# A change to a kernel

A Trainium2 kernel in Tile. Each change is traced through the code before it is run; then its result is given, and at the end why.

## The inputs

From the reference program:

~~~python
D_MODEL = 1024
BATCH = 1
SEQ = 256
DEPTH = 2
CHUNK = 64
Q_BLOCK = 128
N_MIXERS = 2
N_RET_LAYERS = (DEPTH + 1) // 2
N_DIFF_LAYERS = DEPTH // 2
MIX_WIDTH = D_MODEL
MEM_LEN = 256
MEM_HEADS = 4
MEM_HEAD_DIM = 64
MEM_WIDTH = MEM_HEADS * MEM_HEAD_DIM
MAIN_WIDTH = MIX_WIDTH - MEM_WIDTH
RET_HEADS = 6
RET_V_DIM = MAIN_WIDTH // RET_HEADS
RET_QK_DIM = RET_V_DIM // 2
DIFF_HEADS = 6
DIFF_HEAD_DIM = MAIN_WIDTH // (2 * DIFF_HEADS)
DIFF_V_DIM = 2 * DIFF_HEAD_DIM
IN_WIDTH = 3 * MAIN_WIDTH + MEM_WIDTH
FFN_DIM = -(-8 * D_MODEL // (3 * 256)) * 256
EPS = 1e-6
DEPTH_2 = 1
N_MEM = 256
GDN_HEAD_DIM = 128
GDN_WIDTH = D_MODEL
GDN_HEADS = GDN_WIDTH // GDN_HEAD_DIM
CONV_WIDTH = 4
GLA_HEADS = 4
GLA_KEY_WIDTH = D_MODEL // 2
GLA_VAL_WIDTH = D_MODEL
GLA_KEY_DIM = GLA_KEY_WIDTH // GLA_HEADS
GLA_VAL_DIM = GLA_VAL_WIDTH // GLA_HEADS
GLA_GATE_RANK = 16
GLA_GATE_TAU = 16.0
XATTN_HEADS = 4
XATTN_HEAD_DIM = D_MODEL // XATTN_HEADS
D_FF = 4 * D_MODEL
NORM_EPS = 1e-6
def setup_inputs(seed=0):
    out = dict(first_inputs(seed))
    for name, value in second_inputs(seed + 1).items():
        if name != "x":
            out[name + "_2"] = value
    return out
def setup_inputs(seed=0):
    import zlib
    import numpy as np
    out = dict(_drawn_inputs(seed))
    spreads = {}
    factors = {'mem_norm_w': 8.0,
     'mem_q_norm_w': 8.0,
     'mem_k_norm_w': 8.0,
     'ret_gn_w': 3.988,
     'diff_q_norm_w': 5.066,
     'diff_k_norm_w': 5.361,
     'diff_lambda_q2': 8.0,
     'diff_subln_w': 5.332,
     'norm_mix_g_2': 4.913,
     'gdn_norm_g_2': 8.0,
     'gla_b_gate_2': 6.62,
     'gla_norm_g_2': 8.0,
     'norm_xattn_g_2': 8.0,
     'norm_mem_g_2': 8.0,
     'norm_mlp_g_2': 16.616,
     'norm_final_g_2': 8.102}
    for name, (base, spread) in spreads.items():
        noise = np.random.default_rng([zlib.crc32(name.encode()), seed]).standard_normal(out[name].shape)
        drawn = base * np.exp(spread * noise) if base else spread * noise
        out[name] = __import__('jax').numpy.asarray(drawn.astype(out[name].dtype))
    for name, factor in factors.items():
        out[name] = (out[name] * factor).astype(out[name].dtype)
    return out
~~~

## The kernel

This version passes the check below. Parts that the changes do not touch are left out, as marked.

~~~python
import math
from contextlib import ExitStack
import numpy as np
import concourse.bass as bass
import concourse.tile as tile
from concourse import mybir
from concourse._compat import with_exitstack
F32 = mybir.dt.float32
F32R = mybir.dt.float32r
U32 = mybir.dt.uint32
AF = mybir.ActivationFunctionType
ALU = mybir.AluOpType
AX = mybir.AxisListType
PSUM = bass.MemoryType.PSUM
P = 128
D = 1024
S = 256
EPS = 1e-6
BIG = 1e30
# ... lines 20 to 31 left out
_COLS = {}
def _constants():
    parts = []
    at = 0
    def put(name, a):
        nonlocal at
        a = np.ascontiguousarray(a, np.float32).reshape(P, -1)
        _COLS[name] = (at, a.shape[1])
        at += a.shape[1]
        parts.append(a)
    i = np.arange(P)
    put('ident', np.eye(P))
    put('ones', np.ones((P, P)))
    put('tri', i[:, None] <= i[None, :])
    put('btri', (i[:, None] <= i[None, :]) & (i[:, None] // 64 == i[None, :] // 64))
    put('mneg', np.where(i[:, None] <= i[None, :], 0.0, -BIG))
    put('m1T', (i[:, None] + 1 == i[None, :]) & (i[:, None] % 2 == 0))
    for b in (1, 2, 4, 8, 16, 32, 64):
        c = np.arange(64)
        blk = c // b
        put(f'lv{b}', (i[:, None] // (2 * b) == blk[None, :]) & (i[:, None] % (2 * b) >= b))
    put('mhalf', np.full((P, 32), -0.5))
    s = np.arange(S)
    dist = np.abs(s[:, None] - s[None, :]).astype(np.float32)
    masked = s[None, :] // 64 > s[:, None] // 64
    md = np.where(masked, np.float32(BIG), dist)
    put('md0', md[:P, :P])
    put('md1', md[P:, :])
# ... lines 60 to 67 left out
class _Builder:
    def __init__(self, ctx, tc, aps, stages):
# ... lines 70 to 75 left out
        self.cp = ent("const", 1)
        self.sp = ent("stream", 4)
        self.wp = ent("work", 1)
        self.tp = ent("tiny", 1)
# ... lines 80 to 86 stand in the diff
    def big(self):
        return self.t('B', F32, (P, 1024))
    def tiny(self, w=8):
        self.n += 1
        return self.tp.tile([P, w], F32, tag="tiny" if w <= 8 else "tiny32", name=f"tiny{self.n}", bufs=40 if w <= 8 else 12)
    def psum(self, shape=(P, 512)):
        self.n += 1
        return self.ps.tile(list(shape), F32, tag="sm", name=f"ps{self.n}")
    def acc(self, shape=(P, 512)):
        self.n += 1
        return self.pa.tile(list(shape), F32, tag="acc", name=f"acc{self.n}")
    def c(self, name):
        o, w = _COLS[name]
        return self.const[:, o:o + w]
    def tt(self, out, a, b, op=ALU.mult, eng=None):
        (eng or self.nc.vector).tensor_tensor(out=out, in0=a, in1=b, op=op)
    def ts(self, out, a, s1, op0=ALU.mult, s2=None, op1=None, eng=None):
        k = {} if op1 is None else {'op1': op1}
        (eng or self.nc.vector).tensor_scalar(out=out, in0=a, scalar1=s1, scalar2=s2, op0=op0, **k)
    def stt(self, out, a, s, b, op0=ALU.mult, op1=ALU.mult):
        self.nc.vector.scalar_tensor_tensor(out=out, in0=a, scalar=s, in1=b, op0=op0, op1=op1)
    def act(self, out, in_, f, scale=1.0, bias=0.0, **k):
        self.nc.scalar.activation(out, in_, f, scale=scale, bias=bias, **k)
    def rsqrt(self, out, in_):
        n = in_.shape[-1]
        self.nc.gpsimd.tensor_tensor(out=out, in0=in_, in1=self.c('mhalf')[:, :n], op=ALU.pow)
    def mm(self, out, lhsT, rhs, start=True, stop=True):
        self.nc.tensor.matmul(out, lhsT, rhs, start=start, stop=stop, skip_group_check=True)
    def tr(self, out, in_):
        self.nc.tensor.transpose(out, in_, self.ident[:in_.shape[0], :in_.shape[0]])
    def split(self, ps, tag, cols=None):
        hi = self.t(tag, F32R, (P, 2, S))
        lo = self.t(tag, F32R, (P, 2, S))
        if cols is None:
            self.nc.scalar.copy(hi, ps)
            self.tt(lo, ps, hi.bitcast(F32), ALU.subtract)
        else:
            for a in range(2):
                self.act(hi[:, a, :], ps[:, a, :], AF.Copy, scale=cols[a])
                self.stt(lo[:, a, :], ps[:, a, :], cols[a], hi[:, a, :].bitcast(F32), ALU.mult, ALU.subtract)
        return [(hi[:, a, :], lo[:, a, :]) for a in range(2)]
    def transpose_pair(self, srcs):
        ps = self.psum((P, 2, S))
        for a in range(2):
            for t in range(2):
                self.tr(ps[:, a, t * P:(t + 1) * P], srcs[a][t])
        return ps
    def to_T(self, x, n, tag, cols=None):
        out = []
        for p in range(n // 2):
# ... lines 137 to 145 stand in the diff
            for c in range(2):
                j = self.t()
                self.act(j, xs[t][:, c * 512:(c + 1) * 512], AF.Square, accum_out=ssq[:, 2 * t + c:2 * t + c + 1])
        ms = self.tiny(2)
# ... lines 150 to 155 left out
    def unit(self, w, k0, nk, cols):
        nc = self.nc
        W = sum(b for _, b in cols)
        self.n += 1
        n = self.n
        raw = self.sp.tile([P, 2, 512], F32, tag="raw", name=f"raw{n}", bufs=4)
        o = 0
        for c0, wd in cols:
            nc.sync.dma_start(out=raw[:, :nk, o:o + wd],
                              in_=w[k0 * P:(k0 + nk) * P, c0:c0 + wd].rearrange("(k p) c -> p k c", p=P))
            o += wd
        hi = self.sp.tile([P, 2, 512], F32R, tag="hi", name=f"hi{n}", bufs=3)
        lo = self.sp.tile([P, 2, 512], F32R, tag="lo", name=f"lo{n}", bufs=3)
        nc.scalar.copy(hi[:, :nk, :W], raw[:, :nk, :W])
        self.lo_count += 1
# ... lines 171 to 190 stand in the diff
        accs = [self.acc((P, 2, S)) for _ in range(W // 256)]
        n = len(hT)
        for k0 in range(0, n, 2):
            hi, lo = self.unit(w, k0, 2, cols)
            for kk in range(2):
                xh, xl = hT[k0 + kk]
                for f in range(W // P):
                    s = slice(f * P, (f + 1) * P)
                    o = accs[f // 2][:, f % 2, :]
                    self.mm(o, hi[:, kk, s], xh, start=(k0 + kk == 0 and f % 2 == 0), stop=False)
                    self.mm(o, hi[:, kk, s], xl, start=False, stop=False)
                    self.mm(o, lo[:, kk, s], xh, start=False, stop=(k0 + kk == n - 1))
        return accs
    def col(self, name, i=0):
        return self.cols[:, self.colat[name] + i:self.colat[name] + i + 1]
# ... lines 206 to 220 stand in the diff
            n = ap.shape[0]
            nc.gpsimd.dma_start(out=rows[at:at + n, :ap.shape[1]], in_=ap)
            if ap.shape[1] == 64:
                nc.gpsimd.dma_start(out=rows[at:at + n, 64:], in_=ap)
# ... lines 225 to 236 stand in the diff
        put('mix', lay(a['norm_mix_g_2']))
        put('gdn', a['gdn_norm_g_2'])
        put('gla', lay(a['gla_norm_g_2']))
# ... lines 240 to 264 stand in the diff
                j = self.t()
                self.act(j, m[t][c], AF.Square, accum_out=ssq[:, 2 * t + c:2 * t + c + 1])
        ms = self.tiny(2)
        v = ssq[:, :4].rearrange("p (t c) -> p t c", c=2)
        self.tt(ms, v[:, :, 0], v[:, :, 1], ALU.add)
        self.ts(ms, ms, 1.0 / D, ALU.mult, EPS, ALU.add)
        r = self.tiny(2)
        self.rsqrt(r, ms)
# ... lines 273 to 279 stand in the diff
        self.act(sq[:, :nh * d], ps, AF.Square)
        ss = self.tiny(nh)
        self.nc.vector.tensor_reduce(out=ss, in_=sq[:, :nh * d].rearrange("p (h d) -> p h d", d=d),
# ... lines 283 to 287 left out
    def bc(self, r, d):
        return r.unsqueeze(2).to_broadcast([P, r.shape[-1], d])
    def h3(self, ap, d):
        return ap.rearrange("p (h d) -> p h d", d=d)
# ... lines 292 to 304 stand in the diff
        mx = self.tiny(2)
        self.nc.vector.tensor_reduce(out=mx, in_=ps, op=ALU.max, axis=AX.X)
# ... lines 307 to 318 stand in the diff
        z = [self.tiny(4) for _ in range(2)]
        pT = []
# ... lines 321 to 347 left out
        ps = self.transpose_pair([[om[:, t * S + a * P:t * S + (a + 1) * P] for t in range(2)] for a in range(2)])
        return self.split(ps, 'H')
    def add_x(self, accs, c, scale=None):
        for t in range(2):
            xs = self.x[t][:, c * 512:(c + 1) * 512]
            if scale is None:
# ... lines 354 to 371 stand in the diff
        self.ts(hr, r, 0.5)
        self.stt(rv, r, 64.0 ** -0.5, r)
        qk = []
        for cols in ([(0, 512)], [(512, 256)]):
# ... lines 376 to 391 left out
        a0 = self.proj(hT, w, [(768, 512)])
        for t in range(2):
            v[t][0] = self.t()
            self.act(v[t][0], a0[t], AF.Copy, scale=rv[:, t:t + 1])
        a1 = self.proj(hT, w, [(1280, 256), (2304, 256)])
# ... lines 397 to 403 stand in the diff
                o = self.psum()
                for hh in range(3):
                    h = hg * 3 + hh
# ... lines 407 to 424 left out
        for t in range(2):
            for hg in range(2):
                e = on[t, hg]
                for lo, hi, c in (((0, 3, 0),) if hg == 0 else ((3, 4, 0), (4, 6, 1))):
                    d = e[:, (lo - 3 * hg) * P:(hi - 3 * hg) * P]
                    base = lo * P - c * 512
                    self.tt(d, d, sg[t, c][:, base:base + (hi - lo) * P])
# ... lines 432 to 438 stand in the diff
        _, r = self.stats(self.x)
        wg, wd = self.a['w_gate_up'][l], self.a['w_down'][l]
        mid = []
        for c in range(11):
            a = self.proj(hT, wg, [(c * 256, 256), (FFN + c * 256, 256)])
            h = self.t()
            for t in range(2):
                s = self.t()
# ... lines 447 to 453 stand in the diff
        return self.to_T(lambda t, f: xs[t][:, f * P:(f + 1) * P], 8, 'H', lambda f: self.col(gname, off + f))
    def diff_layer(self):
        nc, w = self.nc, self.a['w_in'][1]
        hT = self.x_T2('attn', 8)
        ms, r = self.stats(self.x)
        epsms = self.tiny(2)
# ... lines 460 to 468 left out
        ls = self.tiny(2)
        nc.vector.tensor_reduce(out=ls, in_=p3, op=ALU.add, axis=AX.X)
        self.act(ls, ls, AF.Exp)
# ... lines 472 to 554 stand in the diff
                e = self.t()
# ... lines 556 to 562 stand in the diff
        ms, r = self.stats(self.x)
        hr, r2 = self.tiny(2), self.tiny(2)
        self.ts(hr, r, 0.5)
        self.tt(r2, r, r)
        ps = self.psum()
        for t in range(2):
# ... lines 569 to 602 stand in the diff
                self.stt(ga[t][c], ga[t][c], 1.0, y[t], ALU.add, ALU.mult)
        obT = self.to_T(lambda t, f: obn[t][f // 4][:, (f % 4) * P:(f % 4 + 1) * P], 8, 'H',
                        lambda f: self.col('gla', f % 2))
        for c in range(2):
            y = self.proj(obT, self.a['w_branch_gla_2'][0], [(c * 512, 512)])
# ... lines 608 to 614 stand in the diff
        self.n += 1
        par = self.tiny(16)
        nc.gpsimd.dma_start(out=par[:, :8], in_=a['gdn_a_log_2'][0:1, :].to_broadcast([P, 8]))
        nc.gpsimd.dma_start(out=par[:, 8:16], in_=a['gdn_dt_bias_2'][0:1, :].to_broadcast([P, 8]))
# ... lines 619 to 643 stand in the diff
        nc.vector.memset(lg[:, :, 16:17], 1.0)
        zz = self.tiny(16)
# ... lines 646 to 652 left out
        pt = self.psum()
# ... lines 654 to 685 left out
        ps = self.psum()
# ... lines 687 to 691 left out
        self.kds = self.tp.tile([P, 8], F32, name="gdn_kds")
        self.tt(self.kds, ps[:, 16:24], self.ngc[:, 0, :], ALU.add)
        self.act(self.kds, self.kds, AF.Exp)
        self.egc = self.tp.tile([P, 8], F32, name="gdn_egc")
        self.act(self.egc, ps[:, 8:16], AF.Exp)
        self.g, self.beta = g, beta
    def conv(self, hT, w, kind, g):
        out = []
        accs = self.proj_T(hT, w, [(kind * 1024 + g * 512, 512)])
# ... lines 701 to 707 stand in the diff
                self.act(y[:, b, :], xs[:, b, :], AF.Copy, scale=wc(3))
                for d in (1, 2, 3):
                    self.stt(y[:, b, d:], xs[:, b, :S - d], wc(3 - d), y[:, b, d:], ALU.mult, ALU.add)
            th = self.t('T', F32, (P, 2, S))
            self.act(th, y, AF.Tanh, scale=0.5)
            self.stt(y, th, 1.0, y, ALU.add, ALU.mult)
            out.append(y)
        return out
    def gdn(self, g, z):
        nc = self.nc
        zq, zk, zv = z
# ... lines 719 to 739 stand in the diff
        nc.vector.reciprocal(bb, ss[:, 8:16])
        self.tt(bb.rearrange("p (t h) -> p t h", h=4), bb.rearrange("p (t h) -> p t h", h=4), self.beta[:, :, H4])
        vsc = self.tiny(8)
# ... lines 743 to 747 left out
        for t in range(2):
# ... lines 749 to 754 left out
            for h in range(4):
                s = slice(h * P, (h + 1) * P)
                self.stt(e[:, s], ps[:, s], self.ngc[:, t, 4 * g + h:4 * g + h + 1], self.c('mneg'), ALU.add, ALU.add)
            self.act(e, e, AF.Exp)
            E.append(e)
# ... lines 760 to 771 stand in the diff
                self.tr(ps[:, h * P:(h + 1) * P], hT(zv, h)[:, t * P:(t + 1) * P])
            v = self.t()
            self.tt(h4(v), h4(ps), self.bc(vsc[:, t * 4:t * 4 + 4], P))
            vs.append(v)
        A, LT = [], self.big()
# ... lines 777 to 797 left out
        T, U = self.big(), self.big()
# ... lines 799 to 823 left out
        ps = self.psum()
# ... lines 825 to 828 left out
        ps = self.psum()
# ... lines 830 to 832 left out
        self.act(nw, ps, AF.Copy, scale=-1.0)
        ps = self.psum()
# ... lines 835 to 838 left out
        ps = self.psum()
# ... lines 840 to 844 left out
        on = []
# ... lines 846 to 863 left out
    def gla(self, hT, w, ms):
        nc = self.nc
        bc = []
# ... lines 867 to 877 left out
        ge = self.tp.tile([P, 16], F32, name="gla_ge")
# ... lines 879 to 885 stand in the diff
            self.tt(e, q[p], e)
            qe.append(e)
            f = self.t('L', F32, (P, 2, S))
# ... lines 889 to 891 left out
            qd.append(f)
# ... lines 893 to 899 stand in the diff
            d = qs[p]
            self.tt(ch(d), ch(bc[p])[:, :, 63:64].to_broadcast([P, 8, 64]), ch(bc[p]), ALU.subtract)
            self.act(d, d, AF.Exp)
            self.tt(d, k[p], d)
            kdT.append(d)
        v = [[None, None] for _ in range(2)]
# ... lines 906 to 912 stand in the diff
        nc.vector.tensor_single_scalar(mask, self.c('btri'), 0.5, op=ALU.is_gt)
        A, kd = [], []
# ... lines 915 to 933 left out
        for n in range(3):
# ... lines 935 to 941 stand in the diff
                if prev[p] is None:
                    nc.scalar.copy(e, ps)
# ... lines 944 to 949 left out
        on = [[None, None] for _ in range(2)]
        epsms = self.tiny(2)
        self.ts(epsms, ms, 128.0 * EPS)
        for t in range(2):
            for p in range(2):
                ps = self.psum((P, 2, S))
                for b in range(2):
                    h = 2 * p + b
                    self.mm(ps[:, b, :], A[t][:, h * P:(h + 1) * P], vh(t, h), stop=False)
                    for n in (2 * t, 2 * t + 1):
                        if n:
                            rows = slice((n % 2) * 64, (n % 2) * 64 + 64)
# ... lines 962 to 964 left out
                rr = self.head_rms(f, 2, S, epsms[:, t:t + 1])
                self.ts(rr, rr, self.hr[:, t:t + 1])
# ... lines 967 to 1010 stand in the diff
                lg = self.psum((P, 2, S))
                for b in range(2):
                    h = 2 * hp + b
# ... lines 1014 to 1022 left out
                nc.vector.reciprocal(z, z)
# ... lines 1024 to 1029 stand in the diff
                                      for m in range(2)])
            e = self.t('T', F32, (P, 2, S))
            (nc.scalar.copy if h % 2 else nc.vector.tensor_copy)(e, ps)
            o = self.psum((P, 2, S))
            for f in range(2):
# ... lines 1035 to 1041 stand in the diff
        hT = self.x_T2('mlp')
        _, r = self.stats(self.x)
        r2 = self.tiny(2)
        self.tt(r2, r, r)
# ... lines 1046 to 1052 stand in the diff
                lo = self.t(tag, F32R, (P, 2, S))
                self.act(hi, m, AF.Square)
# ... lines 1055 to 1058 left out
    def finish(self):
# ... lines 1060 to 1062 left out
        _, r = self.stats(self.x)
        for t in range(2):
            for c in range(2):
                s = slice(c * 512, (c + 1) * 512)
                self.stt(self.x[t][:, s], self.x[t][:, s], r[:, t:t + 1], g[:, s])
                nc.sync.dma_start(out=self.a['out'][0, t * P:(t + 1) * P, s], in_=self.x[t][:, s])
# ... lines 1069 to 1082 stand in the diff
            self.diff_layer()
        if on('ffn1'):
            self.ffn(1)
# ... lines 1086 to 1092 stand in the diff
            self.finish()
        else:
# ... lines 1095 to 1099 left out
def kernel(**inputs):
# ... lines 1101 to 1104 left out
    for name, a in [(n, inputs[n]) for n in _INS] + [('const', _CONST)]:
        a = np.ascontiguousarray(a)
        arrays[f"in_{name}_dram"] = a
        args.append(nc.dram_tensor(f"in_{name}_dram", a.shape, mybir.dt.from_np(a.dtype), kind="ExternalInput").ap())
    for i, (shape, dtype) in enumerate(_OUTS):
        dt = mybir.dt.from_np(np.dtype(dtype))
        args.append(nc.dram_tensor(f"out_{i}_dram", shape, dt, kind="ExternalOutput").ap())
# ... lines 1112 to 1115 left out
~~~

## The check

Each version is built for the chip and then run in the instruction-level simulator with its race detector on. The run must end, and the outputs must be finite and agree with the reference within bounds. A version can fail by a data race, a semaphore race, a deadlock, NaN or inf, wrong values, a read of memory that it has not written, or a refusal by the build. The simulator fills memory that was never written with NaN and refuses most reads of bytes that still belong to an earlier tile. Tile gives a tile its slot at its first write; tiles of one tag take their slots in the order in which the code first writes them, while other ready work may be reordered; a deadlock over slots is found when the kernel is built. The race detector takes semaphore waits and drains, with what follows from them, as order. Queue order serves between TensorE's matmuls and transposes, except in the row-tile case below; on another engine it does not order a compute instruction's write after an earlier compute instruction's read, whatever the distance. It also counts as data races, when nothing orders them, two engines on one PSUM bank and 32-partition quadrant, reads included; two matmuls from different row tiles of one tiling mode into one bank and quadrant; and two Pool instructions in which different Q7 cores both read or both write the same 16 partitions, the cores being counted from each operand's start partition. A wait on an engine's compute instruction covers its earlier compute instructions. Most reads of SBUF or PSUM bytes last written under another tensor's name are refused, padding included.

## Change 1, to the kernel above

~~~diff
--- before.py
+++ after.py
@@ -80,7 +80,7 @@
         self.pa = ent("acc", 4, space=PSUM)
         self.ps = ent("small", 4, space=PSUM)
         self.lo_count = 0
-    BUFS = {'T': 20, 'L': 15, 'H': 8, 'M': 8, 'mkv': 4, 'XA': 8, 'B': 5}
+    BUFS = {'T': 22, 'L': 24, 'H': 8, 'Z': 12, 'B': 4}
     def t(self, tag='T', dt=F32, shape=(P, 512)):
         self.n += 1
         return self.wp.tile(list(shape), dt, tag=tag, name=f"{tag}{self.n}", bufs=self.BUFS[tag])
@@ -137,9 +137,6 @@
             ps = self.transpose_pair([[x(t, 2 * p + a) for t in range(2)] for a in range(2)])
             out += self.split(ps, tag, None if cols is None else [cols(2 * p + a) for a in range(2)])
         return out
-    def x_T(self, gname):
-        xs = self.x
-        return self.to_T(lambda t, f: xs[t][:, f * P:(f + 1) * P], 8, 'H', lambda f: self.col(gname, f))
     def stats(self, xs):
         ssq = self.tiny()
         for t in range(2):
@@ -171,20 +168,21 @@
         eng = nc.gpsimd if self.lo_count % 4 == 0 else nc.vector
         self.tt(lo[:, :nk, :W], raw[:, :nk, :W], hi[:, :nk, :W].bitcast(F32), ALU.subtract, eng=eng)
         return hi, lo
-    def proj(self, hT, w, cols):
+    def proj(self, hT, w, cols, order=None):
         W = sum(b for _, b in cols)
         accs = [self.acc(), self.acc()]
         n = len(hT)
-        for k0 in range(0, n, 2):
-            hi, lo = self.unit(w, k0, 2, cols)
+        order = order or list(range(n))
+        for i in range(0, n, 2):
+            hi, lo = self.unit(w, order[i], 2, cols)
             for kk in range(2):
-                xh, xl = hT[k0 + kk]
+                xh, xl = hT[order[i] + kk]
                 for t in range(2):
                     s = slice(t * P, (t + 1) * P)
                     o = accs[t][:, :W]
-                    self.mm(o, xh[:, s], hi[:, kk, :W], start=(k0 + kk == 0), stop=False)
+                    self.mm(o, xh[:, s], hi[:, kk, :W], start=(i + kk == 0), stop=False)
                     self.mm(o, xh[:, s], lo[:, kk, :W], start=False, stop=False)
-                    self.mm(o, xl[:, s], hi[:, kk, :W], start=False, stop=(k0 + kk == n - 1))
+                    self.mm(o, xl[:, s], hi[:, kk, :W], start=False, stop=(i + kk == n - 1))
         return [a[:, :W] for a in accs]
     def proj_T(self, hT, w, cols):
         W = sum(b for _, b in cols)
@@ -206,15 +204,27 @@
     def setup(self):
         nc, a = self.nc, self.a
         self.x = [self.cp.tile([P, D], F32, name=f"x{t}") for t in range(2)]
-        for t in range(2):
-            nc.sync.dma_start(out=self.x[t], in_=a['x'][0, t * P:(t + 1) * P, :])
         w = _COLS['_persist'][1]
         self.const = self.cp.tile([P, w], F32, name="constants")
-        nc.scalar.dma_start(out=self.const[:, :2 * P], in_=a['const'][:, :2 * P])
         self.ident = self.c('ident')
-        rows = self.cp.tile([P, P], F32, name="rows")
+        rows_a = self.cp.tile([16, P], F32, name="rows_a")
+        nc.scalar.dma_start(out=rows_a, in_=a['attn_norm_w'].rearrange("l (k p) -> (l k) p", p=P))
+        for t in range(2):
+            for c in range(2):
+                nc.sync.dma_start(out=self.x[t][:, c * 512:(c + 1) * 512],
+                                  in_=a['x'][0, t * P:(t + 1) * P, c * 512:(c + 1) * 512])
+        nc.scalar.dma_start(out=self.const[:, :P], in_=a['const'][:, :P])
+        self.cols = self.cp.tile([P, P + 96 + 4 + 16], F32, name="cols")
+        self.colat = {'attn': P + 100, 'conv': P, 'wqk': P + 96, 'dqk': P + 98}
+        ps = self.psum()
+        self.tr(ps[:, :16], rows_a)
+        nc.vector.tensor_copy(self.cols[:, P + 100:P + 116], ps[:, :16])
+    def setup_rest(self):
+        nc, a = self.nc, self.a
+        w = _COLS['_persist'][1]
+        nc.scalar.dma_start(out=self.const[:, P:], in_=a['const'][:, P:w])
+        rows = self.t()[:, :P]
         nc.vector.memset(rows, 0.0)
-        self.colat = {}
         at = 0
         def put(name, ap):
             nonlocal at
@@ -225,12 +235,11 @@
             self.colat[name] = at
             at += n
         lay = lambda ap: ap.rearrange("l (k p) -> (l k) p", p=P)
-        put('attn', lay(a['attn_norm_w']))
         put('mem', a['mem_norm_w'].rearrange("(k p) -> k p", p=P))
+        put('mq', a['mem_q_norm_w'])
+        put('mk', a['mem_k_norm_w'])
         put('ret', a['ret_gn_w'].rearrange("l h d -> (l h) d"))
         put('ffn', lay(a['ffn_norm_w']))
-        put('mq', a['mem_q_norm_w'])
-        put('mk', a['mem_k_norm_w'])
         put('dq', a['diff_q_norm_w'])
         put('dk', a['diff_k_norm_w'])
         put('sub', a['diff_subln_w'])
@@ -240,25 +249,26 @@
         put('xat', lay(a['norm_xattn_g_2']))
         put('mem2', lay(a['norm_mem_g_2']))
         put('mlp', lay(a['norm_mlp_g_2']))
-        crows = self.cp.tile([96, P], F32, name="crows")
+        crows = self.t()[:96, :P]
         nc.gpsimd.dma_start(out=crows, in_=a['gdn_conv_w_2'][0].rearrange("t (f p) -> (t f) p", p=P))
-        nc.scalar.dma_start(out=self.const[:, 2 * P:], in_=a['const'][:, 2 * P:w])
         ps = self.psum()
         self.tr(ps[:, :P], rows)
         self.tr(ps[:, P:P + 96], crows)
-        self.cols = self.cp.tile([P, P + 96 + 4], F32, name="cols")
         nc.vector.tensor_copy(self.cols[:, :P + 96], ps[:, :P + 96])
-        self.colat['conv'] = P
-        self.colat['wqk'] = P + 96
-        self.colat['dqk'] = P + 98
         q, k = self.colat['mq'], self.colat['mk']
         self.stt(self.cols[:, P + 96:P + 98], self.cols[:, q:q + 2], 0.125, self.cols[:, k:k + 2])
         self.stt(self.col('dqk'), self.col('dq'), 0.125, self.col('dk'))
+        self.gw = [self.cp.tile([P, 8, 32], dt, name=f"gate_w{i}") for i, dt in enumerate((F32, F32R, F32R))]
+        for o, c0 in ((0, 4096), (16, 7184)):
+            nc.gpsimd.dma_start(out=self.gw[0][:, :, o:o + 16],
+                                in_=a['w_in_2'][0][:, c0:c0 + 16].rearrange("(k p) c -> p k c", p=P))
+        nc.scalar.copy(self.gw[1], self.gw[0])
+        self.tt(self.gw[2], self.gw[0], self.gw[1].bitcast(F32), ALU.subtract)
     def mem_T(self, ap, gname):
-        m = [[self.t('L') for _ in range(2)] for _ in range(2)]
+        m = [[self.t() for _ in range(2)] for _ in range(2)]
         for t in range(2):
             for c in range(2):
-                self.nc.scalar.dma_start(out=m[t][c], in_=ap[0, t * P:(t + 1) * P, c * 512:(c + 1) * 512])
+                self.nc.sync.dma_start(out=m[t][c], in_=ap[0, t * P:(t + 1) * P, c * 512:(c + 1) * 512])
         ssq = self.tiny()
         for t in range(2):
             for c in range(2):
@@ -273,7 +283,7 @@
         for t in range(2):
             for c in range(2):
                 self.ts(m[t][c], m[t][c], r[:, t:t + 1])
-        return self.to_T(lambda t, f: m[t][f // 4][:, (f % 4) * P:(f % 4 + 1) * P], 8, 'M',
+        return self.to_T(lambda t, f: m[t][f // 4][:, (f % 4) * P:(f % 4 + 1) * P], 8, 'Z',
                          lambda f: self.col(gname, f))
     def head_rms(self, ps, nh, d, epsms):
         sq = self.t()
@@ -292,13 +302,13 @@
     def mem_kv(self, l):
         accs = self.proj(self.memT, self.a['w_mem_kv'][l], [(0, 512)])
         kn = self.t()
-        mv = self.t('mkv', F32, (P, 2, S))
+        mv = self.t('L', F32, (P, 2, S))
         for t in range(2):
             r = self.head_rms(accs[t][:, :S], 4, 64, EPS)
             self.tt(self.h3(kn[:, t * S:(t + 1) * S], 64), self.h3(accs[t][:, :S], 64), self.bc(r, 64))
             self.nc.scalar.copy(mv[:, t, :], accs[t][:, S:])
         ps = self.transpose_pair([[kn[:, t * S + a * P:t * S + (a + 1) * P] for t in range(2)] for a in range(2)])
-        mkT = self.t('mkv', F32, (P, 2, S))
+        mkT = self.t('L', F32, (P, 2, S))
         self.ts(mkT, ps, self.col('wqk', l))
         return mkT, mv
     def softmax_rows(self, ps, out, z, n=S):
@@ -307,12 +317,14 @@
         self.ts(mx, mx, -1.0)
         for a in range(2):
             self.act(out[:, a, :], ps[:, a, :], AF.Exp, bias=mx[:, a:a + 1], accum_out=z[:, a:a + 1])
-    def mem_attn(self, qc, mkv, epsms):
-        mkT, mv = mkv
+    def mem_q(self, qc, epsms):
         qn = self.t()
         for t in range(2):
             r = self.head_rms(qc[t], 4, 64, epsms[:, t:t + 1])
             self.tt(self.h3(qn[:, t * S:(t + 1) * S], 64), self.h3(qc[t], 64), self.bc(r, 64))
+        return qn
+    def mem_attn(self, qn, mkv):
+        mkT, mv = mkv
         ps = self.transpose_pair([[qn[:, t * S + a * P:t * S + (a + 1) * P] for t in range(2)] for a in range(2)])
         qT = self.t('T', F32, (P, 2, S))
         self.nc.vector.tensor_copy(qT, ps)
@@ -354,18 +366,19 @@
                 self.tt(xs, accs[t], xs, ALU.add)
             else:
                 self.stt(xs, accs[t], scale if isinstance(scale, float) else scale[:, t:t + 1], xs, ALU.mult, ALU.add)
-    def out_proj(self, hT, w, scale=None):
+    def out_proj(self, hT, w, scale=None, order=None):
         for c in range(2):
-            self.add_x(self.proj(hT, w, [(c * 512, 512)]), c, scale)
+            self.add_x(self.proj(hT, w, [(c * 512, 512)], order), c, scale)
     def ret_layer(self):
         nc, w = self.nc, self.a['w_in'][0]
-        hT = self.x_T('attn')
+        hT = self.x_T2('attn')
         ms, r = self.stats(self.x)
+        self.setup_rest()
         dec = []
         for h in range(6):
             o, n = _COLS[f'dec{h}']
             d = self.t('L')
-            nc.scalar.dma_start(out=d[:, :n], in_=self.a['const'][:, o:o + n])
+            nc.sync.dma_start(out=d[:, :n], in_=self.a['const'][:, o:o + n])
             dec.append(d[:, :n])
         epsms, hr, rv = self.tiny(2), self.tiny(2), self.tiny(2)
         self.ts(epsms, ms, EPS)
@@ -397,7 +410,9 @@
         for t in range(2):
             v[t][1] = self.t()
             self.act(v[t][1][:, :S], a1[t][:, :S], AF.Copy, scale=rv[:, t:t + 1])
-        omT = self.mem_attn([a1[t][:, S:] for t in range(2)], self.mkv[0], epsms)
+        qn = self.mem_q([a1[t][:, S:] for t in range(2)], epsms)
+        self.memT = self.mem_T(self.a['mem'], 'mem')
+        omT = self.mem_attn(qn, self.mem_kv(0))
         on = {}
         for t in range(2):
             for hg in range(2):
@@ -432,7 +447,8 @@
                 for h in range(3):
                     og[t][hg * 3 + h] = e[:, h * P:(h + 1) * P]
         oT = self.to_T(lambda t, f: og[t][f], 6, 'H', lambda f: self.col('ret', f))
-        self.out_proj(oT + omT, self.a['w_out'][0])
+        self.mkv1 = self.mem_kv(1)
+        self.out_proj(oT + omT, self.a['w_out'][0], order=[6, 7, 0, 1, 2, 3, 4, 5])
     def ffn(self, l):
         nc = self.nc
         hT = self.x_T2('ffn', 8 * l)
@@ -447,7 +463,7 @@
                 self.act(s[:, :S], a[t][:, :S], AF.Silu, scale=r[:, t:t + 1])
                 self.stt(h[:, t * S:(t + 1) * S], a[t][:, S:], r[:, t:t + 1], s[:, :S])
             ps = self.transpose_pair([[h[:, t * S + b * P:t * S + (b + 1) * P] for t in range(2)] for b in range(2)])
-            mid += self.split(ps, 'L' if c < 7 else 'M')
+            mid += self.split(ps, 'Z' if c < 6 else 'L')
         self.out_proj(mid, wd)
     def x_T2(self, gname, off=0):
         xs = self.x
@@ -472,83 +488,81 @@
         nlam = self.tiny(1)
         self.tt(nlam, ls[:, 1:2], ls[:, 0:1], ALU.subtract)
         self.ts(nlam, nlam, -LAMBDA_INIT, ALU.add)
-        qkT = []
-        for c in range(3):
-            a = self.proj(hT, w, [(c * 512, 512)])
-            n = []
+        v = [[None, None] for _ in range(2)]
+        a1 = self.proj(hT, w, [(2048, 512)])
+        for t in range(2):
+            v[t][1] = self.t()
+            self.act(v[t][1][:, :S], a1[t][:, :S], AF.Copy, scale=r[:, t:t + 1])
+        qn = self.mem_q([a1[t][:, S:] for t in range(2)], epsms)
+        aT = {}
+        ez = [self.tiny(6) for _ in range(2)]
+        for hp in range(3):
+            a = self.proj(hT, w, [(hp * 256, 256), (768 + hp * 256, 256)])
+            nrm = []
             for t in range(2):
                 rr = self.head_rms(a[t], 8, 64, epsms[:, t:t + 1])
                 e = self.t()
                 self.tt(self.h3(e, 64), self.h3(a[t], 64), self.bc(rr, 64))
-                n.append(e)
+                nrm.append(e)
+            qk = []
             for p in range(2):
-                ps = self.transpose_pair([[n[t][:, (2 * p + b) * P:(2 * p + b + 1) * P] for t in range(2)]
+                ps = self.transpose_pair([[nrm[t][:, (2 * p + b) * P:(2 * p + b + 1) * P] for t in range(2)]
                                           for b in range(2)])
                 e = self.t('T', F32, (P, 2, S))
-                for b in range(2):
-                    if c * 4 + 2 * p + b < 6:
-                        self.ts(e[:, b, :], ps[:, b, :], self.col('dqk'))
-                    else:
-                        nc.scalar.copy(e[:, b, :], ps[:, b, :])
-                qkT.append(e)
-        v = [[None, None] for _ in range(2)]
-        a0 = self.proj(hT, w, [(1536, 512)])
-        for t in range(2):
-            v[t][0] = self.t()
-            self.act(v[t][0], a0[t], AF.Copy, scale=r[:, t:t + 1])
-        a1 = self.proj(hT, w, [(2048, 512)])
-        for t in range(2):
-            v[t][1] = self.t()
-            self.act(v[t][1][:, :S], a1[t][:, :S], AF.Copy, scale=r[:, t:t + 1])
-        omT = self.mem_attn([a1[t][:, S:] for t in range(2)], self.mkv[1], epsms)
-        on = {}
-        for t in range(2):
-            n = (t + 1) * P
-            md = self.c('md0' if t == 0 else 'md1')
-            z = [self.tiny(6) for _ in range(2)]
-            aT = []
-            for hp in range(3):
+                if p == 0:
+                    self.ts(e, ps, self.col('dqk'))
+                else:
+                    nc.scalar.copy(e, ps)
+                qk.append(e)
+            if hp == 0:
+                omT = self.mem_attn(qn, self.mkv1)
+            if hp == 1:
+                a0 = self.proj(hT, w, [(1536, 512)])
+                for t in range(2):
+                    v[t][0] = self.t()
+                    self.act(v[t][0], a0[t], AF.Copy, scale=r[:, t:t + 1])
+            for t in range(2):
+                n = (t + 1) * P
+                md = self.c('md0' if t == 0 else 'md1')
                 ps = [self.psum((P, 2, S)) for _ in range(2)]
                 for b in range(2):
-                    h = 2 * hp + b
                     for c in range(2):
                         s = slice(c * 64, c * 64 + 64)
-                        q = qkT[h // 2][s, h % 2, t * P:(t + 1) * P]
-                        k = qkT[(6 + h) // 2][s, (6 + h) % 2, :n]
-                        self.mm(ps[c][:, b, :n], q, k)
+                        self.mm(ps[c][:, b, :n], qk[0][s, b, t * P:(t + 1) * P], qk[1][s, b, :n])
                 e = [self.t('T', F32, (P, 2, S)) for _ in range(2)]
+                z = [self.tiny(2) for _ in range(2)]
                 for c in range(2):
                     for b in range(2):
                         slope = 2.0 ** (-8.0 * (2 * hp + b + 1) / 6)
                         self.stt(e[c][:, b, :n], md, -slope, ps[c][:, b, :n], ALU.mult, ALU.add)
-                    self.softmax_rows(e[c][:, :, :n], e[c][:, :, :n], z[c][:, 2 * hp:2 * hp + 2], n)
+                    self.softmax_rows(e[c][:, :, :n], e[c][:, :, :n], z[c], n)
                 f = self.tiny(2)
-                self.nc.vector.reciprocal(f, z[1][:, 2 * hp:2 * hp + 2])
-                self.stt(f, f, nlam, z[0][:, 2 * hp:2 * hp + 2])
+                self.nc.vector.reciprocal(f, z[1])
+                self.stt(f, f, nlam, z[0])
+                self.stt(ez[t][:, 2 * hp:2 * hp + 2], z[0], EPS, z[0])
+                pt = self.psum((P, 2, 2, P))
                 for b in range(2):
-                    h = 2 * hp + b
                     self.stt(e[0][:, b, :n], e[1][:, b, :n], f[:, b:b + 1], e[0][:, b, :n], ALU.mult, ALU.add)
-                    pt = self.psum((P, 2, P))
                     for j in range(t + 1):
-                        self.tr(pt[:, j, :], e[0][:, b, j * P:(j + 1) * P])
-                    at = self.t()
-                    at = at[:, :n].rearrange("p (j i) -> p j i", i=P)
-                    nc.scalar.copy(at, pt[:, :t + 1, :])
-                    aT.append(at)
-            ez = self.tiny(6)
-            self.stt(ez, z[0], EPS, z[0])
+                        self.tr(pt[:, b, j, :], e[0][:, b, j * P:(j + 1) * P])
+                at = self.t('L', F32, (P, 2, 2, P))
+                nc.scalar.copy(at[:, :, :t + 1, :], pt[:, :, :t + 1, :])
+                aT[t, hp] = at
+        self.xk = self.xattn_k()
+        on = {}
+        for t in range(2):
             for hg in range(2):
                 o = self.psum()
                 for hh in range(3):
                     h = hg * 3 + hh
                     for j in range(t + 1):
-                        self.mm(o[:, hh * P:(hh + 1) * P], aT[h][:, j, :],
+                        self.mm(o[:, hh * P:(hh + 1) * P], aT[t, h // 2][:, h % 2, j, :],
                                 v[j][h // 4][:, (h % 4) * P:(h % 4 + 1) * P], start=(j == 0), stop=(j == t))
                 sq = self.t()
                 self.act(sq[:, :384], o[:, :384], AF.Square)
                 ss = self.tiny(3)
                 nc.vector.tensor_reduce(out=ss, in_=self.h3(sq[:, :384], P), op=ALU.add, axis=AX.X)
-                self.stt(ss, ss, 1.0 / P, ez[:, hg * 3:hg * 3 + 3], ALU.mult, ALU.add)
+                self.stt(ss, ss, 1.0 / P, ez[t][:, hg * 3:hg * 3 + 3], ALU.mult, ALU.add)
                 rr = self.tiny(3)
                 self.rsqrt(rr, ss)
                 self.ts(rr, rr, 1.0 - LAMBDA_INIT)
@@ -556,7 +570,7 @@
                 self.tt(self.h3(e[:, :384], P), self.h3(o[:, :384], P), self.bc(rr, P))
                 on[t, hg] = e
         oT = self.to_T(lambda t, f: on[t, f // 3][:, (f % 3) * P:(f % 3 + 1) * P], 6, 'H', lambda f: self.col('sub'))
-        self.out_proj(oT + omT, self.a['w_out'][1])
+        self.out_proj(oT + omT, self.a['w_out'][1], order=[6, 7, 0, 1, 2, 3, 4, 5])
     def mixer(self):
         nc, w = self.nc, self.a['w_in_2'][0]
         hT = self.x_T2('mix')
@@ -569,34 +583,39 @@
             d = self.t()
             self.ts(d[:, :P], self.ident, r[:, t:t + 1])
             self.mm(ps[:, t * P:(t + 1) * P], self.c('ones'), d[:, :P])
-        R = self.t('L')
-        nc.vector.tensor_copy(R[:, :S], ps[:, :S])
-        self.Rb = R[:, :S].unsqueeze(1).to_broadcast([P, 2, S])
+        R = self.cp.tile([P, S], F32, name="token_scale")
+        nc.vector.tensor_copy(R, ps[:, :S])
+        self.Rb = R.unsqueeze(1).to_broadcast([P, 2, S])
         self.hr, self.r2 = hr, r2
         self.gates(hT, w, r)
+        on = []
+        for g in range(2):
+            z = [self.conv(hT, w, kind, g) for kind in range(3)]
+            on.append(self.gdn(g, z))
+        obn = self.gla(hT, w, ms)
         oaT = []
         for g in range(2):
-            z = [self.conv(hT, w, kind, g) for kind in range(3)]
-            on = self.gdn(g, z)
             a = self.proj(hT, w, [(3072 + g * 512, 512)])
+            e = [self.t('L') for _ in range(2)]
             for t in range(2):
-                e = self.t('L')
-                self.act(e, a[t], AF.Tanh, scale=hr[:, t:t + 1])
+                self.act(e[t], a[t], AF.Tanh, scale=hr[:, t:t + 1])
+                self.stt(e[t], e[t], 1.0, a[t], ALU.add, ALU.mult)
+                self.tt(e[t], e[t], on[g][t])
+            oaT += self.to_T(lambda t, f: e[t][:, f * P:(f + 1) * P], 4, 'Z', lambda f: self.col('gdn'))
+        for c in range(2):
+            a = self.proj(hT, w, [(6160 + c * 512, 512)])
+            for t in range(2):
+                e = self.t()
+                self.act(e, a[t], AF.Tanh, scale=self.hr[:, t:t + 1])
                 self.stt(e, e, 1.0, a[t], ALU.add, ALU.mult)
-                self.tt(e, e, on[t])
-                on[t] = e
-            oaT += self.to_T(lambda t, f: on[t][:, f * P:(f + 1) * P], 4, 'M', lambda f: self.col('gdn'))
-        obn = self.gla(hT, w, ms)
+                self.tt(obn[t][c], obn[t][c], e)
         m = [[self.t('L') for _ in range(2)] for _ in range(2)]
-        for c in range(2):
-            gb = self.proj(hT, w, [(8224 + c * 512, 512)])
-            for t in range(2):
-                self.act(m[t][c], gb[t], AF.Tanh, scale=hr[:, t:t + 1])
         ga = [[self.t('L') for _ in range(2)] for _ in range(2)]
-        for c in range(2):
-            g = self.proj(hT, w, [(7200 + c * 512, 512)])
-            for t in range(2):
-                self.act(ga[t][c], g[t], AF.Tanh, scale=hr[:, t:t + 1])
+        for c0, d in ((8224, m), (7200, ga)):
+            for c in range(2):
+                g = self.proj(hT, w, [(c0 + c * 512, 512)])
+                for t in range(2):
+                    self.act(d[t][c], g[t], AF.Tanh, scale=hr[:, t:t + 1])
         for c in range(2):
             y = self.proj(oaT, self.a['w_branch_gdn_2'][0], [(c * 512, 512)])
             for t in range(2):
@@ -608,7 +627,7 @@
             for t in range(2):
                 self.stt(m[t][c], m[t][c], 1.0, y[t], ALU.add, ALU.mult)
                 self.tt(m[t][c], m[t][c], ga[t][c], ALU.add)
-        mT = self.to_T(lambda t, f: m[t][f // 4][:, (f % 4) * P:(f % 4 + 1) * P], 8, 'M')
+        mT = self.to_T(lambda t, f: m[t][f // 4][:, (f % 4) * P:(f % 4 + 1) * P], 8, 'Z')
         self.out_proj(mT, self.a['w_out_2'][0], 0.5)
     def gates(self, hT, w, r):
         nc, a = self.nc, self.a
@@ -619,25 +638,15 @@
         w2 = self.t('T')
         nc.gpsimd.dma_start(out=w2[:16, :], in_=a['gla_w_gate2_2'][0])
         nc.gpsimd.dma_start(out=w2[16:17, :], in_=a['gla_b_gate_2'])
-        raw = self.t('T')
-        hi = self.t('T', F32R)
-        lo = self.t('T', F32R)
-        rv = raw.rearrange("p (k c) -> p k c", c=32)
-        for o, c0 in ((0, 4096), (16, 7184)):
-            for k in range(8):
-                nc.gpsimd.dma_start(out=rv[:, k, o:o + 16], in_=w[k * P:(k + 1) * P, c0:c0 + 16])
-        W = 256
-        nc.scalar.copy(hi[:, :W], raw[:, :W])
-        self.tt(lo[:, :W], raw[:, :W], hi[:, :W].bitcast(F32), ALU.subtract)
+        _, hi, lo = self.gw
         ps = self.psum()
         for t in range(2):
             s = slice(t * P, (t + 1) * P)
             o = ps[:, t * 32:(t + 1) * 32]
             for k in range(8):
-                kc = slice(k * 32, (k + 1) * 32)
-                self.mm(o, hT[k][0][:, s], hi[:, kc], start=(k == 0), stop=False)
-                self.mm(o, hT[k][0][:, s], lo[:, kc], start=False, stop=False)
-                self.mm(o, hT[k][1][:, s], hi[:, kc], start=False, stop=(k == 7))
+                self.mm(o, hT[k][0][:, s], hi[:, k, :], start=(k == 0), stop=False)
+                self.mm(o, hT[k][0][:, s], lo[:, k, :], start=False, stop=False)
+                self.mm(o, hT[k][1][:, s], hi[:, k, :], start=False, stop=(k == 7))
         g = self.tp.tile([P, 2, 8], F32, name="gdn_g")
         beta = self.tp.tile([P, 2, 8], F32, name="gdn_beta")
         lg = self.tp.tile([P, 2, 32], F32, name="lgate")
@@ -701,7 +710,7 @@
         for p in range(2):
             xs = self.t('T', F32, (P, 2, S))
             self.tt(xs, accs[p], self.Rb)
-            y = self.t('T', F32, (P, 2, S))
+            y = self.t('Z', F32, (P, 2, S))
             for b in range(2):
                 f = kind * 8 + g * 4 + 2 * p + b
                 wc = lambda tap: self.col('conv', tap * 24 + f)
@@ -719,21 +728,19 @@
         H4 = slice(4 * g, 4 * g + 4)
         hT = lambda zz, h: zz[h // 2][:, h % 2, :]
         h4 = lambda ap: self.h3(ap, P)
-        one = self.c('ones')[:, 0:1]
-        sqs = {}
-        for n, zz in (('q', zq), ('k', zk)):
-            for p in range(2):
-                s = self.t('T', F32, (P, 2, S))
-                self.act(s, zz[p], AF.Square)
-                sqs[n, p] = s
-        ps = self.psum()
-        for i, n in enumerate('qk'):
+        kd, wz, vs = self.t(), self.t(), []
+        ss = self.tiny(16)
+        for i, zz in enumerate((zq, zk)):
             for t in range(2):
+                ps = self.psum()
                 for h in range(4):
-                    c = i * 8 + t * 4 + h
-                    self.mm(ps[:, c:c + 1], sqs[n, h // 2][:, h % 2, t * P:(t + 1) * P], one)
-        ss = self.tiny(16)
-        self.ts(ss, ps[:, :16], 4e-6, ALU.add)
+                    self.tr(ps[:, h * P:(h + 1) * P], hT(zz, h)[:, t * P:(t + 1) * P])
+                sq = self.t()
+                self.act(sq, ps, AF.Square)
+                nc.vector.tensor_reduce(out=ss[:, i * 8 + t * 4:i * 8 + t * 4 + 4], in_=h4(sq), op=ALU.add, axis=AX.X)
+                if i:
+                    self.tt(h4(kd if t == 0 else wz), h4(ps), self.bc((self.kds if t == 0 else self.egc)[:, H4], P))
+        self.ts(ss, ss, 4e-6, ALU.add)
         epsq = self.tiny(8)
         self.ts(epsq, ss[:, :8], 128.0 * EPS)
         bb = self.tiny(8)
@@ -760,12 +767,6 @@
             if t == 1:
                 eg1 = self.t()
                 self.act(eg1, ps, AF.Exp)
-        kd, wz, vs = self.t(), self.t(), []
-        for t in range(2):
-            ps = self.psum()
-            for h in range(4):
-                self.tr(ps[:, h * P:(h + 1) * P], hT(zk, h)[:, t * P:(t + 1) * P])
-            self.tt(h4(kd if t == 0 else wz), h4(ps), self.bc((self.kds if t == 0 else self.egc)[:, H4], P))
         for t in range(2):
             ps = self.psum()
             for h in range(4):
@@ -879,7 +880,7 @@
         q = self.proj_T(hT, w, [(4112, 512)])
         qs = []
         for p in range(2):
-            d = self.t('T', F32, (P, 2, S))
+            d = self.t('L', F32, (P, 2, S))
             self.tt(ch(d), ch(bc[p]), ch(bc[p])[:, :, 32:33].to_broadcast([P, 8, 64]), ALU.subtract)
             e = self.t('L', F32, (P, 2, S))
             self.act(e, d, AF.Exp)
@@ -893,7 +894,7 @@
             qs.append(d)
         k = self.proj_T(hT, w, [(4624, 512)])
         for p in range(2):
-            e = self.t('T', F32, (P, 2, S))
+            e = self.t('L', F32, (P, 2, S))
             self.act(e, qs[p], AF.Exp, scale=-1.0)
             self.tt(e, k[p], e)
             ke.append(e)
@@ -906,7 +907,7 @@
         for c in range(2):
             a = self.proj(hT, w, [(5136 + c * 512, 512)])
             for t in range(2):
-                v[t][c] = self.t('XA')
+                v[t][c] = self.t('L')
                 self.act(v[t][c], a[t], AF.Copy, scale=self.r2[:, t:t + 1])
         vh = lambda t, h: v[t][h // 2][:, (h % 2) * S:(h % 2 + 1) * S]
         mask = self.tp.tile([P, P], U32, name="gla_mask")
@@ -935,7 +936,7 @@
             rows = slice((n % 2) * 64, (n % 2) * 64 + 64)
             for p in range(2):
                 ps = self.psum((P, 2, S))
-                e = self.t('XA', F32, (P, 2, S))
+                e = self.t('T', F32, (P, 2, S))
                 for b in range(2):
                     h = 2 * p + b
                     self.mm(ps[:, b, :], kd[n // 2][rows, h * P:(h + 1) * P], vh(n // 2, h)[rows, :])
@@ -967,44 +968,37 @@
                 o = self.t()
                 self.tt(self.h3(o, S), ps, self.bc(rr, S))
                 on[t][p] = o
+        return on
+    def xattn_k(self):
+        mT = self.mem_T(self.a['mem_2'], 'mem2')
+        k = []
         for c in range(2):
-            a = self.proj(hT, w, [(6160 + c * 512, 512)])
-            for t in range(2):
-                e = self.t()
-                self.act(e, a[t], AF.Tanh, scale=self.hr[:, t:t + 1])
-                self.stt(e, e, 1.0, a[t], ALU.add, ALU.mult)
-                self.tt(on[t][c], on[t][c], e)
-        return on
-    def xattn_kv(self):
-        a = self.a
-        mT = self.mem_T(a['mem_2'], 'mem2')
-        k, v = [], []
-        for c in range(2):
-            for ps in self.proj_T(mT, a['xattn_wk_2'][0], [(c * 512, 512)]):
-                e = self.t('XA', F32, (P, 2, S))
+            for ps in self.proj_T(mT, self.a['xattn_wk_2'][0], [(c * 512, 512)]):
+                e = self.t('L', F32, (P, 2, S))
                 self.nc.scalar.copy(e, ps)
                 k.append(e)
+        return k
+    def xattn_v(self):
+        mT = self.mem_T(self.a['mem_2'], 'mem2')
         v = [[None, None] for _ in range(2)]
         for c in range(2):
-            for t, ps in enumerate(self.proj(mT, a['xattn_wv_2'][0], [(c * 512, 512)])):
-                v[t][c] = self.t('XA')
+            for t, ps in enumerate(self.proj(mT, self.a['xattn_wv_2'][0], [(c * 512, 512)])):
+                v[t][c] = self.t('L')
                 self.nc.scalar.copy(v[t][c], ps)
-        return k, v
-    def xattn(self, kv):
+        return v
+    def xattn(self, k):
         nc, a = self.nc, self.a
-        k, v = kv
         hT = self.x_T2('xat')
         _, r = self.stats(self.x)
-        rs = self.tiny(2)
+        rs, nrs = self.tiny(2), self.tiny(2)
         self.ts(rs, r, 1.0 / 16.0)
+        self.ts(nrs, rs, -1.0)
         q = []
         for c in range(2):
             for ps in self.proj_T(hT, a['xattn_wq_2'][0], [(c * 512, 512)]):
                 e = self.t('L', F32, (P, 2, S))
                 nc.vector.tensor_copy(e, ps)
                 q.append(e)
-        nrs = self.tiny(2)
-        self.ts(nrs, rs, -1.0)
         pn = {}
         for t in range(2):
             for hp in range(2):
@@ -1024,6 +1018,7 @@
                 for b in range(2):
                     self.ts(e[:, b, :], e[:, b, :], z[:, b:b + 1])
                 pn[t, hp] = e
+        v = self.xattn_v()
         oT = []
         for h in range(4):
             ps = self.transpose_pair([[pn[t, h // 2][:, h % 2, m * P:(m + 1) * P] for t in range(2)]
@@ -1035,7 +1030,7 @@
                 c = (2 * h + f) * P
                 for m in range(2):
                     self.mm(o[:, f, :], v[m][c // 512][:, c % 512:c % 512 + P], e[:, m, :], start=(m == 0), stop=(m == 1))
-            oT += self.split(o, 'M')
+            oT += self.split(o, 'Z')
         self.out_proj(oT, a['xattn_wo_2'][0])
     def mlp(self):
         nc, a = self.nc, self.a
@@ -1046,7 +1041,7 @@
         mid = []
         for c in range(8):
             for p, ps in enumerate(self.proj_T(hT, a['mlp_w1_2'][0], [(c * 512, 512)])):
-                tag = 'M' if c < 2 else ('XA' if c < 4 else 'L') if len(mid) < 30 else 'T'
+                tag = 'Z' if c < 3 else 'L'
                 m = self.t('T', F32, (P, 2, S))
                 self.ts(m, ps, 0.0, ALU.max)
                 hi = self.t(tag, F32R, (P, 2, S))
@@ -1069,14 +1064,13 @@
     def run(self):
         on = lambda n: self.stages is None or n in self.stages
         self.setup()
-        self.mkv = [None, None]
-        if on('ret') or on('diff'):
-            self.memT = self.mem_T(self.a['mem'], 'mem')
-            for l, n in enumerate(('ret', 'diff')):
-                if on(n):
-                    self.mkv[l] = self.mem_kv(l)
         if on('ret'):
             self.ret_layer()
+        else:
+            self.setup_rest()
+            if on('diff'):
+                self.memT = self.mem_T(self.a['mem'], 'mem')
+                self.mkv1 = self.mem_kv(1)
         if on('ffn0'):
             self.ffn(0)
         if on('diff'):
@@ -1086,7 +1080,7 @@
         if on('mix'):
             self.mixer()
         if on('xattn'):
-            self.xattn(self.xattn_kv())
+            self.xattn(self.xk if on('diff') else self.xattn_k())
         if on('mlp'):
             self.mlp()
         if on('final'):
~~~

### Trace

1. Hunks in order.
 - `BUFS`: tags M, mkv and XA go, Z 12 comes, T 20 to 22, L 15 to 24, B 5 to 4.
 - `x_T` is removed; `x_T2` replaces it.
 - `proj`: `order` permutes k-tiles; start and stop follow the trip index.
 - `setup`/`setup_rest`: the constant load is split at column 128; new tiles `rows_a`, wider `cols`, `gate_w0..2`; `rows` and `crows` move to tag T.
 - `mem_T`: staging on T, result on Z, DMA on sync. `mem_kv`: L.
 - `mem_q` is split from `mem_attn`; `out_proj` takes `order`.
 - `ret_layer`: `x_T2`, `stats`, then `setup_rest`; memory keys and values are made inside.
 - `ffn`: Z then L.
 - `diff_layer`: one loop over three head pairs, `omT` at hp 0, `xattn_k` after the loop.
 - `mixer`: R becomes `token_scale` in the const pool; gdn and gla run before the gates. `gates` reads `self.gw`.
 - `conv` y on Z; `gdn` norms by transposes; `gla`, `xattn`, `mlp` and `run` get new tags and calls.

2. `proj` with `order=[6, 7, 0, 1, 2, 3, 4, 5]`. Trip i=0: `unit(w, 6, 2, cols)` loads weight rows 768 to 1023 and `hT[6]`, `hT[7]` are `omT`; start is set at i+kk=0. Middle trip i=4: order 2, rows 256 to 511. Last trip i=6: order 4, stop at i+kk=7. Each pair is consecutive, so `order[i] + kk` matches `order[i+1]`. Each accumulator has its own bank, and its first matmul alone carries start. The sums are the same terms in another sequence.

3. Column table. `cols` is 128+96+4+16 = 244 wide. `attn` sits at 228 to 243, written from `ps[:, :16]` after `self.tr(ps[:, :16], rows_a)`, whose identity slice is 16 by 16. `x_T2('attn', 8)` reaches 228+15 = 243. `setup_rest` writes 0 to 223, then 224 to 227 from earlier columns. No overlap and no gap in what is read.

4. Constants: does anything read past column 127 before `setup_rest`? `setup` loads only `self.const[:, :P]`, the identity. `setup_rest` loads `self.const[:, P:]`. `ret_layer` calls `ms, r = self.stats(self.x)` before `self.setup_rest()`. The helper `rsqrt` reads `self.c('mhalf')[:, :n]`. By the `put` order mhalf begins at 6*128 + 7*64 = 1216, in the unloaded part. The end of `stats` is left out. Its visible head matches `mem_T`, whose statistics end in `self.rsqrt(r, ms)`. If `stats` ends so too, Pool reads columns 1216 and 1217 before any instruction has written them in code order. This is a strong suspicion of a read of unwritten bytes, resting on a hidden line.

5. H slots in `diff_layer`. `x_T2` makes 4 pairs of hi and lo, so 8 H tiles fill the tag. At hp 0 `omT` wants 2 more, while `hT` is still read by the projections of hp 1 and hp 2 and by `a0`. Is that a cycle? The split of `omT` waits for those projections, and none of them reads `omT`; only `out_proj` does. The waiting split keeps one of four small PSUM slots. A trip of t needs two score banks and one `pt`, three in all. The later work is ready and may be reordered ahead, so the printed lines show no cycle.

6. Z and L counts. `ffn` puts 6 splits, 12 tiles, on Z and 5 splits, 10 tiles, on L, with `xk` holding 4 L: 14 of 24. `mlp`: c<3 gives 6 splits, 12 Z; the other 10 splits give 20 L of 24, `xk` having been read last in `xattn`. `conv` makes 6 Z tiles per group, 12 for two. `oaT` is 8 Z; `mT` needs 8 and takes 4 free, then those released by the projections of `oaT`, which precede it. `xattn_v` takes 8 Z, released by its own projections before the third split of `oT` needs them. These close on count.

7. New operands. The `gdn` squares read PSUM through ScalarE into SBUF, and `tensor_reduce` reads SBUF. `self.kds` and `self.egc` are written in `gates`, before `gdn`. In `gates`, `hi[:, k, :]` is 32 wide, written by `nc.scalar.copy(self.gw[1], self.gw[0])` after two DMAs that together cover all 32 columns. Nothing illegal appears here.

8. SBUF space, per partition. `BUFS` alone moves from 63 tiles of 2048 and 5 of 4096 (149,504) to 66 and 4 (151,552), so the sum must be formed.
 - work: 66*2048 + 4*4096 = 135,168 + 16,384 = 151,552.
 - stream: raw 4*4096, hi 3*4096, lo 3*4096 = 40,960. Running 192,512.
 - x: 2*4096 = 8,192. Running 200,704.
 - constants: 768 + 448 + 32 + 256 + 256 = 1760 columns at least, since `c('md0')` and `c('md1')` are read from this tile; 7,040 bytes. Running 207,744.
 - `rows_a` 512, as a 16-partition tile still takes its bytes on every partition; `cols` 976; `gate_w` 3*1024 = 3,072; `token_scale` 1,024. Running 213,328.
 - tiny: 40*32 + 12*128 = 2,816. Running 216,144.
 - named tiny-pool tiles seen: gdn_g 64, beta 64, lgate 256, kds 32, egc 32, gla_ge 64, gla_mask 512 = 1,024. Total at least 217,168.

9. The limit. The Trainium skill's SBUF page gives 224 KiB active per partition, about 208 KiB usable after the 16 KiB descriptor scratch. The same sum for the version before: 149,504 + 40,960 + 8,192 + 7,040 + rows 512 + crows 512 + cols 912 + 2,816 + 1,024 = 211,472, under that limit by 1,520. It fits, which agrees with its passing. The new version exceeds the limit by at least 4,176 bytes. Can some of it overlap in time? Pools const, stream, work and tiny are entered in the constructor and stay open; each tag keeps its own slots, and the const pool's tiles have distinct names. Removing `rows` and `crows` is already counted. No printed line takes the excess back.

10. Weighing. The space excess follows from printed shapes and the usable size stated by the skill, and it would be met while the kernel is built, before any instruction runs. The early read of mhalf would come second, at run time, as a read of never-written bytes. The remaining uncertainty is the word "about" in the limit. The forecast is a refusal for lack of SBUF space; were the space to suffice, the unwritten constant would be the next failure.

Verdict before the run: the build refuses it (chance of passing: 6 in 100).

### Result

The version was refused by the build.

~~~text
ValueError: Not enough space for pool "tiny" with 3.0625 kb per partition, max_allocated=0 in MemoryType.SB. There was 0 kb per partition left
  Pool allocated at kernel.py:75
  line 1107, in kernel: kernel_body(tc, *args)
~~~

## Trying a fix

Steps 8 and 9 found this shortage. The message's pool "tiny" needs 3.0625 kb, 3136 bytes, with 0 kb left after const, stream and work. One raw slot returns 4096 bytes. Step 4's early mhalf read is mended by moving `self.setup_rest()` up.

~~~diff
--- before.py
+++ after.py
@@ -156,5 +156,5 @@
         self.n += 1
         n = self.n
-        raw = self.sp.tile([P, 2, 512], F32, tag="raw", name=f"raw{n}", bufs=4)
+        raw = self.sp.tile([P, 2, 512], F32, tag="raw", name=f"raw{n}", bufs=3)
         o = 0
         for c0, wd in cols:
@@ -373,6 +373,6 @@
         nc, w = self.nc, self.a['w_in'][0]
         hT = self.x_T2('attn')
+        self.setup_rest()
         ms, r = self.stats(self.x)
-        self.setup_rest()
         dec = []
         for h in range(6):
~~~

The earlier pools already fitted, so 4096 freed bytes hold the 3136 of tiny. Each raw tile serves only its own `unit` call, so three slots bring no cycle. `setup_rest` uses no result of `stats`, so the move is safe, and mhalf is then written first. The remaining risk is a slot deadlock in T or L, whose use rests partly on hidden lines. Chance of passing: 80 in 100.

The patched version passed the check.

The pass confirms that one `raw` slot fewer makes the pools fit; the patch cures the fault for the check, and nothing was run on a chip. It gives up the fourth `raw` buffer, a load ahead; two T slots would free the same 4,096 bytes. The cause states "Step 4's early mhalf read" as fact, but the end of `stats` is left out. Moving `self.setup_rest()` was not tested alone, so its need is not proven.

## Why change 1 failed

The rule is the message's: a pool must fit in what is left, and the pools of the constructor are open together. By the Trainium skill's SBUF page about 208 KiB are usable.

Recounted from the printed shapes, with 64 bytes inferred for the unprinted `ngc`, the failing version takes at least 215,952 bytes, about 3,100 too many. The kernel before the change comes to 210,256, and that margin protected it. The patched version comes to 211,856.

On a chip. The build refuses this version, so no program exists and nothing reaches a chip.

The trace in hindsight. The forecast was right, by steps 8 and 9. Numbers in them are false.

Step 8, "768 + 448 + 32 + 256 + 256 = 1760": `md[:P, :P]` is 128 wide, so 1,632 columns, 6,528 bytes. "12*128": no printed `tiny` call is wider than 16, so 12*64 = 768; with the 1,024 of named tiles and likely 64 for the unprinted `ngc`, this meets the message's size. "at least 217,168" should be 215,952.

Step 9: "211,472" is 210,256, "under that limit by 1,520" is about 2,600, and "at least 4,176" is about 3,100.

Step 3, "then 224 to 227": `wqk` takes 224 and 225 and `self.col('dqk')` is the one column 226, so no printed line writes or reads 227; the step's conclusion stands.

Step 4's early read of `mhalf` rests on the left-out end of `stats`, and no run tested it. The patched version rules it out by loading the constants before `stats`. Its pass, with the T, L, H and Z counts of the change kept, also settles step 5's slot doubt.

To carry over. When a change raises a tag's buffer count or adds persistent tiles, sum every open SBUF pool in bytes against the usable size, taking each width from the slice or call that makes it.
